# A change to a kernel

A Trainium2 kernel in Tile. Each change is traced through the code before it is run; then its result is given, and at the end why.

## The inputs

From the reference program:

~~~python
D_MODEL = 1024
BATCH = 1
SEQ = 512
DEPTH = 1
ATTN_HEADS = D_MODEL // 256
ATTN_HEAD_DIM = 64
ATTN_V_DIM = 2 * ATTN_HEAD_DIM
ATTN_QK_WIDTH = ATTN_HEADS * 2 * ATTN_HEAD_DIM
ATTN_V_WIDTH = ATTN_HEADS * ATTN_V_DIM
Q_BLOCK = 128
NEG_INF = -1e30
REL_BUCKETS = 32
REL_MAX_DISTANCE = 128
SSM_GROUP_CH = 16
SSM_WIDTH = D_MODEL // 2
SSM_GROUPS = SSM_WIDTH // SSM_GROUP_CH
SSM_STATE = 64
SSM_DT_MIN = 1e-3
SSM_DT_MAX = 1e-1
SSM_EIG_MAX_RE = -1e-4
N_BRANCHES = 2
SPLIT_Q = ATTN_QK_WIDTH
SPLIT_K = SPLIT_Q + ATTN_QK_WIDTH
SPLIT_V = SPLIT_K + ATTN_V_WIDTH
SPLIT_U = SPLIT_V + SSM_WIDTH
IN_WIDTH = SPLIT_U + N_BRANCHES * D_MODEL
MOE_GROUPS = 4
MOE_EXPERTS_PER_GROUP = 8
MOE_EXPERTS = MOE_GROUPS * MOE_EXPERTS_PER_GROUP
MOE_TOP_K = 2
MOE_D_FF = D_MODEL // 2
MOE_BLOCK = 256
NORM_EPS = 1e-6
SUBLN_EPS = 1e-5
kernel_name = 'hybrid_diffattn_s5_hiermoe_block'
~~~

The reference program's inputs, by name, type and shape:

~~~text
x: float32 [1, 512, 1024]
c: float32 [1, 1024]
w_ada: float32 [1, 1024, 6144]
b_ada: float32 [1, 6144]
norm1_g: float32 [1, 1024]
w_in: float32 [1, 1024, 4096]
rel_bias: float32 [32, 4]
lambda_q1: float32 [1, 64]
lambda_k1: float32 [1, 64]
lambda_q2: float32 [1, 64]
lambda_k2: float32 [1, 64]
subln_g: float32 [1, 128]
ssm_lambda_re: float32 [1, 32, 64]
ssm_lambda_im: float32 [1, 32, 64]
ssm_log_step: float32 [1, 32]
ssm_b_re: float32 [1, 32, 64, 16]
ssm_b_im: float32 [1, 32, 64, 16]
ssm_c_re: float32 [1, 32, 16, 64]
ssm_c_im: float32 [1, 32, 16, 64]
ssm_d: float32 [1, 32, 16]
w_glu: float32 [1, 512, 1024]
w_proj_attn: float32 [1, 512, 1024]
w_proj_ssm: float32 [1, 512, 1024]
w_out: float32 [1, 1024, 1024]
norm2_g: float32 [1, 1024]
w_router_group: float32 [1, 1024, 4]
b_router_group: float32 [1, 4]
w_router_expert: float32 [1, 4, 1024, 8]
b_router_expert: float32 [1, 4, 8]
w_expert_in: float32 [1, 32, 1024, 1024]
w_expert_out: float32 [1, 32, 512, 1024]
final_g: float32 [1024]
~~~

## The kernel

This version passes the check below. Parts that the changes do not touch are left out, as marked.

~~~python
import math
from contextlib import ExitStack
import concourse.bass as bass
import concourse.tile as tile
from concourse import mybir
from concourse._compat import with_exitstack
F32 = mybir.dt.float32
F32R = mybir.dt.float32r
BF16 = mybir.dt.bfloat16
I32 = mybir.dt.int32
AF = mybir.ActivationFunctionType
OP = mybir.AluOpType
AX = mybir.AxisListType
PSUM = bass.MemoryType.PSUM
DRAM = bass.MemoryType.DRAM
T, D = 512, 1024
KC = D // 128
NT = T // 128
NE = 32
CAP = 64
H = 4
NST = 16
MAGIC = 12582912.0
TWO_PI = 2.0 * math.pi
# ... lines 25 to 28 left out
LAMBDA_INIT = 0.8 - 0.6 * math.exp(-0.3 * 0)
SUBLN_EPS = 1e-5
LN2_HI = 0.693359375
LN2_LO = math.log(2.0) - LN2_HI
NWS = 4
NWH = 4
RING = 16
COL = {"c": 0, "bada": 8, "g1": 24, "subg": 32, "lre": 33, "lim": 49, "ls": 65, "dsk": 81, "ident": 85, "sel": 213}
NCOL = 217
CST = {"iota": 0, "ustr": 512, "tri": 640, "tri4": 704, "i64": 720, "tok": 784}
NCST = 792
def _ap(t, off, pat):
    a = t[:] if not isinstance(t, bass.AP) else t
    return bass.AP(tensor=a.tensor, offset=a.offset + off, ap=pat)
@with_exitstack
def hybrid_block(ctx: ExitStack, tc: tile.TileContext, x, cols, cst, ada_a, ada_b, b_rows, bc_rows, lamv, relb,
                 onehot, units, rw, rb, bpad, cpad, w_ein, w_eout, out, dbg=None):
    nc = tc.nc
    V, S, G, TE = nc.vector, nc.scalar, nc.gpsimd, nc.tensor
    dbg = dbg or {}
    def dump(name, t):
        if name in dbg:
            nc.sync.dma_start(dbg[name], t)
    per = ctx.enter_context(tc.tile_pool(name="per", bufs=1))
    psum = ctx.enter_context(tc.tile_pool(name="psum", bufs=1, space=PSUM))
    dram = ctx.enter_context(tc.tile_pool(name="dram", bufs=1, space=DRAM))
    def bank(i, shape=(128, 512), name=None):
        return psum.tile(list(shape), F32, tag=f"b{i}", name=name or f"bank{i}")
    p1 = ExitStack()
    late = p1.enter_context(tc.tile_pool(name="late", bufs=1))
    early = p1.enter_context(tc.tile_pool(name="early", bufs=1))
    mid = p1.enter_context(tc.tile_pool(name="mid", bufs=1))
    def t1(tag, shape, dt=F32, name=None):
        pool = late if tag[:-1] == "tmp" else mid if tag[:-1] in ("BT", "CT", "sgA", "xs") else early
        return pool.tile(list(shape), dt, tag=tag, name=name or tag)
    def tt(o, a, b, op, eng=None):
        (eng or V).tensor_tensor(o, a, b, op=op)
    def ts(o, a, s1, op0, s2=None, op1=None, eng=None):
        (eng or V).tensor_scalar(o, a, s1, s2, op0=op0, **({"op1": op1} if op1 is not None else {}))
    def stt(o, a, s, b, op0, op1, **k):
        V.scalar_tensor_tensor(o, a, s, b, op0=op0, op1=op1, **k)
    def f32(a):
        return a.bitcast(F32)
    colt = per.tile([128, NCOL], F32, name="colt")
    nc.sync.dma_start(colt, cols)
    xs = [per.tile([128, D], F32, name=f"X{i}", tag=f"X{i}") for i in range(NT)]
    for i in range(NT):
        nc.sync.dma_start(xs[i], x[i * 128:(i + 1) * 128, :])
    cstt = per.tile([128, NCST], F32, name="cstt")
# ... lines 78 to 80 left out
    def col(name, n=1, off=0):
        return colt[:, COL[name] + off:COL[name] + off + n]
    def const(name, v, dt=F32, shape=(128, 1)):
        t = per.tile(list(shape), dt, name=name)
        V.memset(t, v)
        return t
    eps6 = const("eps6", 1e-6)
    halfpi = const("halfpi", math.pi / 2)
    NU = 52
    wu, wst = {}, {}
    def load(u):
        if u not in wst:
            if u < 48:
                wst[u] = late.tile([128, 1024], F32, tag="WS", bufs=NWS, name=f"ws{u}")
            else:
                wst[u] = per.tile([128, 1024], F32, tag=f"HH{u - 48}", name=f"ws{u}")
            nc.sync.dma_start(wst[u], units[u])
    def unit(u):
        if u in wu:
            return wu[u]
        load(u)
        st = wst[u]
        hi = mid.tile([128, 1024], F32R, tag="WH", bufs=NWH, name=f"wh{u}")
        lo = mid.tile([128, 1024], F32R, tag="WL", bufs=NWH, name=f"wl{u}")
        S.activation(hi, st, AF.Copy)
        tt(lo, st, f32(hi), OP.subtract)
        wu[u] = [(hi[:, 512 * q:512 * q + 512], lo[:, 512 * q:512 * q + 512]) for q in range(2)]
        return wu[u]
    def ahead(u):
        for v in range(u, min(u + 2, NU)):
            unit(v)
    def blk(b, n=1):
        if b % 8 == 0:
            ahead(b // 8)
        hi, lo = unit(b // 8)[(b % 8) // 4]
        o = 128 * (b % 4)
        return hi[:, o:o + 128 * n], lo[:, o:o + 128 * n]
    def mm3(o, w, xx, start, stop, w_first=True):
        wh, wl = w
        xh, xl = xx
        prs = ((wh, xh), (wh, xl), (wl, xh))
        for i, (a, b) in enumerate(prs):
            if not w_first:
                a, b = b, a
            TE.matmul(o, a, b, start=start and i == 0, stop=stop and i == 2)
    def mm3x(o, st, mv, start, stop):
        (sh, sl), (mh, ml) = st, mv
        for i, (a, b) in enumerate(((sh, mh), (sh, ml), (sl, mh))):
            TE.matmul(o, a, b, start=start and i == 0, stop=stop and i == 2)
    cact = early.tile([128, KC], F32, name="cact")
    S.activation(cact, col("c", 8), AF.Silu)
    c32 = early.tile([128, KC, 32], F32, name="c32")
    V.tensor_copy(c32, cact[:, :, None].to_broadcast([128, KC, 32]))
    def sl(t, i):
        return t[:, i]
    def pair(shape=(128, 2, 512), name="pair"):
        return psum.tile(list(shape), F32, tag="b23", name=name)
    def two(i, name):
        if i == 0:
            return [bank(0, name=name), bank(1, name=name)]
        t = pair(name=name)
        return [t[:, 0], t[:, 1]]
    prm = early.tile([128, 32, NST], F32, name="prm")
    names = ("lr", "st", "mag", "ang", "k", "r", "ar", "sn", "cs", "are", "aim", "fh", "fl", "f2h", "f2l", "den", "nr",
             "cor", "coi", "t0", "t1", "mag2", "a2r", "a2i", "er", "ei", "nei")
    P_ = {n: prm[:, i] for i, n in enumerate(names)}
    lre, lim, lst = col("lre", NST), col("lim", NST), col("ls", NST)
    ki = early.tile([128, NST], I32, name="ki")
    def exp_(o, v, k, r):
        ts(r, v, -87.0, OP.max, 88.0, OP.min)
        ts(k, r, 1.0 / math.log(2.0), OP.mult, MAGIC, OP.add)
        ts(k, k, -MAGIC, OP.add)
        stt(r, k, -LN2_HI, r, OP.mult, OP.add)
        stt(r, k, -LN2_LO, r, OP.mult, OP.add)
        ts(o, r, 1.0 / 5040, OP.mult)
        for f in (720, 120, 24, 6, 2, 1):
            stt(o, o, 1.0 / f, r, OP.add, OP.mult)
        ts(ki, k, 127.0, OP.add)
        ts(ki, ki, 23, OP.logical_shift_left)
        stt(o, o, 1.0, ki.bitcast(F32), OP.add, OP.mult)
    def params_a():
        p = P_
        ts(p["lr"], lre, -1e-4, OP.min)
        exp_(p["st"], lst, p["k"], p["t1"])
        tt(p["t0"], p["lr"], p["st"], OP.mult)
        exp_(p["mag"], p["t0"], p["k"], p["t1"])
        tt(p["ang"], lim, p["st"], OP.mult)
    def params_b():
        p = P_
        src = p["ang"]
        for _ in range(2):
# ... lines 172 to 176 left out
            src = p["r"]
        ts(p["r"], p["r"], 3.1415925, OP.min, -3.1415925, OP.max)
        stt(p["ar"], p["r"], -1.0, p["r"], OP.mult, OP.max)
        S.activation(p["sn"], p["r"], AF.Sin)
        S.activation(p["cs"], p["ar"], AF.Sin, bias=halfpi, scale=-1.0)
# ... lines 182 to 210 left out
    def w32(a):
        return a[:, :, None].to_broadcast([128, NST, 32])
    def v32(a):
        return a.rearrange("p (t h) -> p t h", h=32)
    def rsqrt(o, v, tmp):
        ts(o.bitcast(I32), v.bitcast(I32), -0.5, OP.mult, 1597463007.0, OP.add)
        for _ in range(3):
            stt(tmp, o, -0.5, v, OP.mult, OP.mult)
            tt(tmp, tmp, o, OP.mult)
            stt(o, tmp, 1.5, o, OP.add, OP.mult)
    st4 = per.tile([128, 4, NT], F32, name="st4")
# ... lines 222 to 224 left out
        S.activation(scr, xs[i], AF.Square, accum_out=st4[:, 0, i:i + 1])
# ... lines 226 to 232 left out
    tx = [late.tile([128, 512], F32, tag="mag", bufs=2, name="tx") for i in range(2)]
    BT = [t1(f"BT{i}", [128, 2, 4, 128], name=f"BT{i}") for i in range(2)]
    CT = [t1(f"CT{i}", [128, 2, NST, 32], name=f"CT{i}") for i in range(2)]
    G0 = early.tile([128, 4, 32], F32, name="G0")
    def cmul(o_re, o_im, a_re, a_im, b_re, b_im, tmp):
        tt(o_re, a_re, b_re, OP.mult)
        tt(tmp, a_im, b_im, OP.mult)
        tt(o_re, o_re, tmp, OP.subtract)
        tt(o_im, a_re, b_im, OP.mult)
        tt(tmp, a_im, b_re, OP.mult)
        tt(o_im, o_im, tmp, OP.add)
    def load_bc():
        nc.sync.dma_start(bp, bpad)
        nc.sync.dma_start(CT[0].rearrange("p r t h -> p r (t h)"), cpad)
    def setup_b():
        cmul(v32(bb[0]), v32(bb[1]), w32(P_["cor"]), w32(P_["coi"]), v32(bp[:, 0]), v32(bp[:, 1]), v32(tx[0]))
        cmul(v32(abb[0]), v32(abb[1]), w32(P_["are"]), w32(P_["aim"]), v32(bb[0]), v32(bb[1]), v32(tx[0]))
    def setup_t():
        for i, e in enumerate((bb, abb)):
            for ri in range(2):
                ps = bank(6, name="bt")
                for c in range(4):
                    TE.transpose(ps[:, c * 128:(c + 1) * 128], e[ri][:, c * 128:(c + 1) * 128], ident)
                S.copy(BT[i][:, ri].rearrange("p c s -> p (c s)"), ps)
    def setup_c():
# ... lines 258 to 260 left out
        ts(c0[:, 1], c0[:, 1], -1.0, OP.mult)
        ps = bank(6, (128, 4, 32), name="g0")
        for c in range(4):
            for j in range(4):
                for ri in range(2):
                    t_ = 4 * c + j
                    TE.matmul(ps[32 * j:32 * j + 32, c], bb[ri][:, 32 * t_:32 * t_ + 32], c0[:, ri, t_], start=ri == 0,
                              stop=ri == 1, skip_group_check=True)
        S.copy(G0, ps)
    cosT, sinT, magT = [None] * 4, [None] * 4, [None] * 4
    def bT(a, c):
        return a[:, 4 * c:4 * c + 4][:, :, None].to_broadcast([128, 4, 128])
    def table(c):
# ... lines 274 to 285 left out
        S.activation(sinT[c], ph, AF.Sin, scale=6.283185)
        stt(kk, ph, -1.0, ph, OP.mult, OP.max)
        S.activation(cosT[c], kk, AF.Sin, bias=halfpi, scale=-TWO_PI)
        s4 = slice(4 * c, 4 * c + 4)
        cmul(P_["er"][:, s4], P_["ei"][:, s4], P_["a2r"][:, s4], P_["a2i"][:, s4], cosT[c][:, :, 127], sinT[c][:, :, 127],
             P_["t0"][:, s4])
    hh = [per.tile([128, 2, T], F32R, tag=f"HH{k}", name=f"hh{k}") for k in range(4)]
    hl = [per.tile([128, 2, T], F32R, tag=f"HL{k}", name=f"hl{k}") for k in range(4)]
    def hT(k):
        return hh[k // 2][:, k % 2], hl[k // 2][:, k % 2]
    ADA_TAGS = [["sgA0", "sgA1", "xs0", "xs1"], [("k0", "k1"), ("k2", "k3"), ("v0", "v1"), ("v2", "v3")],
                [("q0", "q1"), ("q2", "q3"), ("cos2", "sin2"), ("cos3", "sin3")], ["sgA0", "sgA1", "xs0", "xs1"]]
    au = {}
    def load_ada(cc):
        for i in range(4):
            tg = ADA_TAGS[cc][i]
            src_ = ada_a[4 * cc + i]
            if isinstance(tg, str):
                a = t1(tg, [128, 4, 256], name=f"ada{cc}{i}")
                nc.sync.dma_start(a, src_)
                au[cc, i] = [a[:, k] for k in range(4)]
            else:
                au[cc, i] = []
                for h_ in range(2):
# ... lines 310 to 322 left out
    gsc = early.tile([128, 4, 2, 2], F32, name="gsc")
    def mod_quarter(cc):
        mv = bank(6, (128, 132), name="mv")
        for k in range(KC):
            for j in range(2):
                for piece in range(2):
                    o = 32 * (2 * j + piece)
                    TE.matmul(mv[o:o + 32, :128], c32[:, k], au[cc, 2 * piece + k // 4][k % 4][:, 128 * j:128 * j + 128],
                              start=k == 0, stop=k == KC - 1, skip_group_check=True)
        row = early.tile([128, 128], F32, tag="mrow", name="mrow")
        S.copy(row, mv[:, :128])
        cp = mv[:, 128:132]
        TE.matmul(cp, row, col("sel", 4), start=True, stop=True)
        g, s_ = gsc[:, cc, 0], gsc[:, cc, 1]
        tt(g, cp[:, 0:4:2], col("bada", 2, 2 * cc), OP.add)
# ... lines 338 to 340 left out
    def xpose_x(k):
        xTp[k] = bank(7, name="xT")
        for i in range(NT):
            TE.transpose(xTp[k][:, i * 128:(i + 1) * 128], xs[i][:, k * 128:(k + 1) * 128], ident)
    def make_h(k):
        g = gsc[:, k // 2, 0, k % 2:k % 2 + 1]
        s_ = gsc[:, k // 2, 1, k % 2:k % 2 + 1]
        hf = late.tile([128, T], F32, tag="hf", bufs=2, name="hf")
        S.activation(hT(k)[0], xTp[k], AF.Identity, scale=g, bias=s_)
        S.activation(hf, xTp[k], AF.Identity, scale=g, bias=s_)
        tt(hT(k)[1], hf, f32(hT(k)[0]), OP.subtract)
    acc = two(0, "acc0") + two(1, "acc2") + [bank(m, name=f"acc{m}") for m in (4, 5)]
    def group0(k):
        for m in range(6):
            mm3(acc[m], blk(6 * k + m), hT(k), k == 0, k == KC - 1)
# ... lines 356 to 373 left out
    for c in range(4):
        t = t1(f"u{c}", [128, T])
        S.copy(t, acc[c])
        uT.append(t)
    qT, kT, vt = [None] * 4, [None] * 4, [None] * 4
    def q_evac(h, ps):
        qT[h] = t1(f"q{h}", [128, T])
        S.activation(qT[h], ps, AF.Copy, scale=0.125)
    q_evac(0, acc[4])
    q_evac(1, acc[5])
    dump("u", uT[0])
    dump("q", qT[0])
    flip = [0]
    def abank(name="acc"):
        flip[0] ^= 1
        return bank(flip[0], name=name)
    def in_chunk(b0):
        ps = abank()
        for k in range(KC):
            mm3(ps, blk(b0 + k), hT(k), k == 0, k == KC - 1)
            tick()
        return ps
    def do_qk(m):
        ps = in_chunk(48 + 8 * m)
        if m < 2:
            q_evac(2 + m, ps)
        else:
            kT[m - 2] = t1(f"k{m - 2}", [128, T], name=f"kT{m - 2}")
            S.copy(kT[m - 2], ps)
    def do_v():
        ps = [bank(b, name="vps") for b in (0, 1, 5, 6)]
        for k in range(KC):
            xh, xl = hT(k)
            vw = blk(96 + 4 * k, 4)
            for i in range(NT):
                tk = slice(i * 128, (i + 1) * 128)
                mm3x(ps[i], (xh[:, tk], xl[:, tk]), vw, k == 0, k == KC - 1)
                tick()
        for i in range(NT):
            vt[i] = t1(f"v{i}", [128, T], name=f"vt{i}")
            S.copy(vt[i], ps[i])
    SGS = ["BT0", "BT1", "CT0", "CT1"]
    SGA = ["sgA0", "sgA1", "xs0", "xs1"]
    thA, thS = [None] * 4, [None] * 4
    def do_gate(br, m):
        lst_, tg = ((thA, SGA[m // 2]), (thS, SGS[m // 2]))[br]
        ps = in_chunk(128 + 64 * br + 8 * m)
        if m % 2 == 0:
            lst_[m // 2] = t1(tg, [128, 2, T], name=f"th{br}{m}")
        S.activation(lst_[m // 2][:, m % 2], ps, AF.Tanh, scale=0.5)
    ygh, ygl = [None] * 4, [None] * 4
    def sh4(a, jj):
        return a[:, 2 * jj:2 * jj + 2, None].to_broadcast([128, 2, 2, 128])
    def ssm_rotate(c, zz, jj):
        zr, zi = zz
        bu = pair((128, 2, 2, 256), "bu")
        for j2 in range(2):
            j = 2 * jj + j2
            u2 = uT[c][32 * j:32 * j + 32].rearrange("p (n two) -> p n two", two=2)
            for ri in range(2):
                for par in range(2):
                    TE.matmul(bu[:, j2, ri], BT[1 - par][32 * j:32 * j + 32, ri, c], u2[:, :, par], start=par == 0,
                              stop=par == 1)
        m12 = t1("tmp0", [128, 2, 2, 2, 128], name="m12")
        m34 = t1("tmp1", [128, 2, 2, 2, 128], name="m34")
        cs, sn = sh4(cosT[c], jj), sh4(sinT[c], jj)
        r4, i4 = (bu[:, :, ri].rearrange("p j (a b) -> p j a b", a=2) for ri in range(2))
        tt(m12[:, 0], r4, cs, OP.mult)
        tt(m12[:, 1], i4, sn, OP.mult)
        tt(m34[:, 0], i4, cs, OP.mult)
        tt(m34[:, 1], r4, sn, OP.mult)
        tt(zr[:, :, 2 * jj:2 * jj + 2].rearrange("p a j b -> p j a b"), m12[:, 0], m12[:, 1], OP.add)
        tt(zi[:, :, 2 * jj:2 * jj + 2].rearrange("p a j b -> p j a b"), m34[:, 0], m34[:, 1], OP.subtract)
    def ssm_mag(c):
        mg = late.tile([128, 4, 128], F32, tag="mag", bufs=2, name="mag")
        V.tensor_copy(mg, bT(P_["mag2"], c))
        V.memset(mg[:, :, 0:1], 0.0)
        return mg
    def ssm_scan(c, zz, mg, a):
        zr, zi = zz
        s4 = slice(4 * c, 4 * c + 4)
        er, ei = P_["er"][:, s4], P_["ei"][:, s4]
        mgf = mg.rearrange("p j b -> p (j b)")
        if a:
            it = early.tile([128, 4, 4], F32, tag="inj", bufs=2, name="inj")
            lr_, li_ = zr[:, 0, :, 127], zi[:, 0, :, 127]
            cmul(it[:, 0], it[:, 1], er, ei, lr_, li_, it[:, 2])
            tt(zr[:, 1, :, 0], zr[:, 1, :, 0], it[:, 0], OP.add)
            tt(zi[:, 1, :, 0], zi[:, 1, :, 0], it[:, 1], OP.add)
        for z in zz:
            v = z[:, a].rearrange("p j b -> p (j b)")
            V.tensor_tensor_scan(v, mgf, v, 0.0, op0=OP.mult, op1=OP.add)
    def ssm_back(c, zz, x_, jj):
        m12 = t1("tmp0", [128, 2, 2, 2, 128], name="m12")
        m34 = t1("tmp1", [128, 2, 2, 2, 128], name="m34")
        cs, sn = sh4(cosT[c], jj), sh4(sinT[c], jj)
        r4, i4 = (z[:, :, 2 * jj:2 * jj + 2].rearrange("p a j b -> p j a b") for z in zz)
        tt(m12[:, 0], r4, cs, OP.mult)
        tt(m12[:, 1], i4, sn, OP.mult)
        tt(m34[:, 0], i4, cs, OP.mult)
        tt(m34[:, 1], r4, sn, OP.mult)
        for o, m, op in ((x_[0], m12, OP.subtract), (x_[1], m34, OP.add)):
            tt(o[:, 2 * jj:2 * jj + 2, 1:257].rearrange("p j (a b) -> p j a b", a=2), m[:, 0], m[:, 1], op)
    def ssm_states():
        x_ = [t1(f"xs{i}", [128, 4, 257], name="xri"[0:1] + "ri"[i]) for i in range(2)]
        for t in x_:
            V.memset(t[:, :, 0:1], 0.0)
        return x_
    def ssm_y(c, x_):
        yp = bank(4, (128, 2, 256), "yp")
        for ri in range(2):
            for j in range(4):
                TE.matmul(yp[32 * j:32 * j + 32, 1], CT[0][:, ri, 4 * c + j], x_[ri][:, j, 1:257], start=ri == 0,
                          stop=ri == 1, skip_group_check=True)
        for ri in range(3):
            for j in range(4):
                if ri < 2:
                    TE.matmul(yp[32 * j:32 * j + 32, 0], CT[1][:, ri, 4 * c + j], x_[ri][:, j, 0:256], start=ri == 0,
                              stop=False, skip_group_check=True)
                else:
                    TE.matmul(yp[32 * j:32 * j + 32, 0], G0[32 * j:32 * j + 32, c], uT[c][32 * j:32 * j + 32, 0:512:2],
                              start=False, stop=True, skip_group_check=True)
        f = late.tile([128, T], F32, tag="hf", bufs=2, name="yf")
        u2 = uT[c].rearrange("p (n two) -> p two n", two=2)
        stt(f.rearrange("p (n two) -> p two n", two=2), u2, col("dsk", 1, c), yp, OP.mult, OP.add)
        dump(f"ys5{c}", f)
        S.activation(f, f, AF.Gelu_apprx_tanh)
        ygh[c] = t1(f"u{c}", [128, T], F32R, name=f"ygh{c}")
        ygl[c] = t1(f"cos{c}", [128, T], F32R, name=f"ygl{c}")
        S.copy(ygh[c], f)
        tt(ygl[c], f, f32(ygh[c]), OP.subtract)
    def ztiles(c):
        o = 2 * (c % 2)
        return [per.tile([128, 2, 4, 128], F32, tag=f"X{o + i}", name=f"z{i}") for i in range(2)]
    def ssm_steps():
        zz, xx = {0: ztiles(0)}, {}
        ssm_rotate(0, zz[0], 0)
        yield
        ssm_rotate(0, zz[0], 1)
        yield
        table(1)
        yield
        for c in range(4):
            mg = ssm_mag(c)
            ssm_scan(c, zz[c], mg, 0)
            yield
            ssm_scan(c, zz[c], mg, 1)
            yield
            if c:
                ssm_y(c - 1, xx[c - 1])
                bias_load(c - 1)
                yield
            if c + 2 < 4:
                table(c + 2)
                yield
            if c + 1 < 4:
                zz[c + 1] = ztiles(c + 1)
                ssm_rotate(c + 1, zz[c + 1], 0)
                yield
            xx[c] = ssm_states()
            ssm_back(c, zz[c], xx[c], 0)
            yield
            if c + 1 < 4:
                ssm_rotate(c + 1, zz[c + 1], 1)
                yield
            ssm_back(c, zz[c], xx[c], 1)
            yield
        ssm_y(3, xx[3])
        bias_load(3)
        yield
    mrd = dram.tile([4, D], F32, name="mrd")
    mvb = {}
    AD_TAGS = ["sgA0", "sgA1", "AD0"]
    def ada_unit(i):
        r, k = i // 8, i % 8
        if k == 0:
            mvb[r] = bank(7, (128, 256), name="mvb")
        st = t1(AD_TAGS[i % 3], [128, 1024], name="adaw")
        nc.sync.dma_start(st, ada_b[i])
        for j in range(4):
            TE.matmul(mvb[r][32 * j:32 * j + 32], c32[:, k], st[:, 256 * j:256 * j + 256], start=k == 0, stop=k == KC - 1,
                      skip_group_check=True)
        if k == 7:
            mr = early.tile([128, 256], F32, tag="mr", name="mr")
            nc.sync.dma_start(mr, _ap(b_rows, r * D, [[256, 4], [0, 32], [1, 256]]))
            tt(mr, mvb[r], mr, OP.add)
            nc.sync.dma_start(mrd[r:r + 1].rearrange("o (j n) -> (o j) n", j=4), mr[0:128:32])
    oht = late.tile([33, 640], F32, tag="WS", bufs=NWS, name="oht")
    rbt = early.tile([33, H], F32, name="rbt")
    nc.sync.dma_start(oht, onehot)
    nc.sync.dma_start(rbt, relb)
    lamt = early.tile([128, 4, 64], F32, name="lamt")
    nc.sync.dma_start(lamt, _ap(lamv, 0, [[0, 128], [64, 4], [1, 64]]))
    tv = late.tile([4, 640], F32, tag="WS", bufs=NWS, name="tv")
    for j in range(2):
        ps = bank(5 + j, (4, 320), "tvp")
        TE.matmul(ps, rbt, oht[:, 320 * j:320 * j + 320], start=True, stop=True)
        S.copy(tv[:, 320 * j:320 * j + 320], ps)
    tvd = dram.tile([4, 640], F32, name="tvd")
    nc.sync.dma_start(tvd, tv)
    bsd = dram.tile([H, 128, T], F32, name="bsd")
    nc.sync.dma_start(bsd, _ap(tvd, 127, [[640, H], [-1, 128], [1, T]]))
    Bt = {}
    def bias_load(h):
        Bt[h] = t1(f"sin{h}", [128, T], name=f"B{h}")
        nc.sync.dma_start(Bt[h], bsd[h])
    lmt = per.tile([128, 8], F32, name="lmt")
    for j in range(2):
        V.tensor_tensor_reduce(lamt[:, 2 * j], lamt[:, 2 * j], lamt[:, 2 * j + 1], 1.0, 0.0, OP.mult, OP.add,
                               lmt[:, j:j + 1])
    S.activation(lmt[:, 2:4], lmt[:, 0:2], AF.Exp)
    stt(lmt[:, 4:5], lmt[:, 2:3], LAMBDA_INIT, lmt[:, 3:4], OP.add, OP.subtract)
    nlam = lmt[:, 5:6]
    ts(nlam, lmt[:, 4:5], -1.0, OP.mult)
    g08 = lmt[:, 6:7]
    ts(g08, col("subg"), 1.0 - LAMBDA_INIT, OP.mult)
    NSTEP, NSSM, NADA = 112, 31, 84
    steps = ssm_steps()
    done = [0]
    def tick():
        n = done[0]
        done[0] += 1
        if n >= NSTEP:
            return
        if (n + 1) * NSSM // NSTEP > n * NSSM // NSTEP:
            next(steps, None)
        if n < NADA and (n + 1) * 32 // NADA > n * 32 // NADA:
            ada_unit(n * 32 // NADA)
    for m in range(6):
        do_qk(m)
    do_v()
    for m in range(4):
        do_gate(0, m)
    for _ in steps:
        pass
    yah, yal = [None] * 4, [None] * 4
    def attn(h):
        r0 = early.tile([128, 4 * NT], F32, tag="r0", bufs=2, name="r0")
        pv = bank(4, (128, NT, 128), "pv")
        of = late.tile([128, NT, 128], F32, tag="mag", bufs=2, name="of")
        for qb in range(NT):
            n = 128 * (qb + 1)
            pp = per.tile([128, 2, T], F32, tag=f"X{qb}", name="pp")
            sm = early.tile([128, 8], F32, tag="sm", bufs=4, name="sm")
            ps2 = pair(name="sc") if qb % 2 else None
            for m in range(2):
                ps = ps2[:, m] if qb % 2 else bank(5 + m, name="sc")
                r = slice(64 * m, 64 * m + 64)
                TE.matmul(ps[:, :n], qT[h][r, 128 * qb:128 * qb + 128], kT[h][r, :n], start=True, stop=True)
                V.tensor_tensor_reduce(pp[:, m, :n], ps[:, :n], Bt[h][:, T - n:], 1.0, -3e38, OP.add, OP.max,
                                       sm[:, m:m + 1])
            ts(sm[:, 2:4], sm[:, 0:2], -1.0, OP.mult)
            for m in range(2):
                S.activation(pp[:, m, :n], pp[:, m, :n], AF.Exp, bias=sm[:, 2 + m:3 + m], accum_out=sm[:, 4 + m:5 + m])
            V.reciprocal(sm[:, 6:8], sm[:, 4:6])
            V.tensor_copy(r0[:, qb:qb + 1], sm[:, 6:7])
            stt(sm[:, 7:8], sm[:, 4:5], sm[:, 7:8], nlam, OP.mult, OP.mult)
            stt(pp[:, 0, :n], pp[:, 1, :n], sm[:, 7:8], pp[:, 0, :n], OP.mult, OP.add)
            tp = bank(7, (128, 4, 128), "wtp")
            for kb in range(qb + 1):
                TE.transpose(tp[:, kb], pp[:, 0, 128 * kb:128 * kb + 128], ident)
            wT = t1(f"tmp{qb % 2}", [128, NT, 128], name="wT")
            S.copy(wT[:, :qb + 1], tp[:, :qb + 1])
            for kb in range(qb + 1):
                TE.matmul(pv[:, qb], wT[:, kb], vt[kb][:, 128 * h:128 * h + 128], start=kb == 0, stop=kb == qb)
            S.activation(of[:, qb], pv[:, qb], AF.Square, scale=r0[:, qb:qb + 1], accum_out=r0[:, 4 + qb:5 + qb])
        ts(r0[:, 4:8], r0[:, 4:8], 1.0 / 128, OP.mult, SUBLN_EPS, OP.add)
        rsqrt(r0[:, 8:12], r0[:, 4:8], r0[:, 12:16])
        tt(r0[:, 8:12], r0[:, 8:12], r0[:, 0:4], OP.mult)
        tp = bank(7, (128, NT, 128), "otp")
        for qb in range(NT):
            ts(of[:, qb], pv[:, qb], r0[:, 8 + qb:9 + qb], OP.mult)
            TE.transpose(tp[:, qb], of[:, qb], ident)
        f = late.tile([128, T], F32, tag="hf", bufs=2, name="of")
        yah[h] = t1(f"q{h}", [128, T], F32R, name=f"yah{h}")
        yal[h] = t1(f"k{h}", [128, T], F32R, name=f"yal{h}")
        tpf = tp.rearrange("p a b -> p (a b)")
        S.activation(yah[h], tpf, AF.Copy, scale=g08)
        ts(f, tpf, g08, OP.mult)
        dump(f"o{h}", f)
        tt(yal[h], f, f32(yah[h]), OP.subtract)
    fill = [(0, m) for m in range(4, 8)] + [(1, m) for m in range(8)]
    for h in range(H):
        attn(h)
        for br, m in fill[3 * h:3 * h + 3]:
            do_gate(br, m)
    xs = [per.tile([128, D], F32, name=f"x1_{i}", tag=f"X{i}") for i in range(NT)]
    for i in range(NT):
        nc.sync.dma_start(xs[i], x[i * 128:(i + 1) * 128, :])
    ysh, ysl = [None] * 4, [None] * 4
    for i in range(4):
        pl, pg = two(i % 2, "plg")
        for k in range(4):
            mm3(pl, blk(256 + 8 * i + k), (ygh[k], ygl[k]), k == 0, k == 3)
        for k in range(4):
            mm3(pg, blk(256 + 8 * i + 4 + k), (ygh[k], ygl[k]), k == 0, k == 3)
        th = late.tile([128, T], F32, tag="mag", bufs=2, name="thg")
        S.activation(th, pg, AF.Tanh, scale=0.5)
        f = late.tile([128, T], F32, tag="hf", bufs=2, name="ysf")
        stt(f, th, 1.0, pl, OP.add, OP.mult)
        dump(f"ysf{i}", f)
        ysh[i] = t1(f"v{i}", [128, T], F32R, name=f"ysh{i}")
        ysl[i] = t1(f"sin{i}", [128, T], F32R, name=f"ysl{i}")
        S.copy(ysh[i], f)
        tt(ysl[i], f, f32(ysh[i]), OP.subtract)
    gate1 = t1("tmp0", [128, D], name="gate1")
    g2s = t1("tmp1", [128, D], name="g2s")
    sh2 = [late.tile([128, T], F32, tag="mag", bufs=2, name=f"sh2{i}") for i in range(2)]
    gate2 = per.tile([128, D], F32, name="gate2")
    g2row = late.tile([128, D], F32, tag="WS", bufs=NWS, name="g2row")
    nc.sync.dma_start(g2row, _ap(bc_rows, 0, [[0, 128], [1, D]]))
    nc.sync.dma_start(gate1, _ap(mrd, 0, [[0, 128], [1, D]]))
    for q in range(2):
        nc.sync.dma_start(sh2[q], _ap(mrd, D + T * q, [[0, 128], [1, T]]))
    nc.sync.dma_start(g2s, _ap(mrd, 2 * D, [[0, 128], [1, D]]))
    nc.sync.dma_start(gate2, _ap(mrd, 3 * D, [[0, 128], [1, D]]))
    ts(gate1, gate1, 0.5, OP.mult)
    stt(g2s, g2s, 1.0, g2row, OP.add, OP.mult)
    mh, ml = [None] * 4, [None] * 4
    for i in range(4):
        m2s = []
        for m in (2 * i, 2 * i + 1):
            pA, pS = two(m % 2, "pAS")
            for k in range(4):
                mm3(pA, blk(288 + 8 * m + k), (yah[k], yal[k]), k == 0, k == 3)
            for k in range(4):
                mm3(pS, blk(288 + 8 * m + 4 + k), (ysh[k], ysl[k]), k == 0, k == 3)
            a = t1(f"u{m % 2}", [128, T], name="ma")
            b = t1(f"u{2 + m % 2}", [128, T], name="mb")
            m2 = t1(f"cos{m % 4}", [128, T], name="m2")
            stt(a, thA[i][:, m % 2], 1.0, pA, OP.add, OP.mult)
            stt(b, thS[i][:, m % 2], 1.0, pS, OP.add, OP.mult)
            stt(m2, b, 0.5, a, OP.mult, OP.add)
            dump(f"m2_{m}", m2)
            m2s.append(m2)
        mh[i] = t1(SGA[i], [128, 2, T], F32R, name=f"mh{i}")
        ml[i] = t1(SGS[i], [128, 2, T], F32R, name=f"ml{i}")
        for j in range(2):
            S.copy(mh[i][:, j], m2s[j])
            tt(ml[i][:, j], m2s[j], f32(mh[i][:, j]), OP.subtract)
    rwt = late.tile([128, KC, 36], F32, name="rwt")
    nc.sync.dma_start(rwt, rw)
    crow = late.tile([128, 36], F32, name="crow")
    nc.sync.dma_start(crow, _ap(rb, 0, [[0, 128], [1, 36]]))
    ubf = late.tile([128, 128], BF16, name="ubf")
    V.tensor_copy(ubf, cstt[:, CST["ustr"]:CST["ustr"] + 128])
    obf = per.tile([128, 128], BF16, name="obf")
    V.memset(obf, 1.0)
    Msum = [per.tile([128, NE], BF16, name=f"Ms{i}") for i in range(NT)]
    Rm = per.tile([128, NT, NE], F32, name="Rm")
    Rk = per.tile([128, NT, NE], F32, name="Rk")
    Cw = per.tile([128, NT, NE], F32, name="Cw")
    cwt = per.tile([128, NT, NE // 2, 6], F32R, name="cwt")
    nx = per.tile([128, NT, 8], F32, name="nx")
    La = late.tile([128, NT, 36], F32, name="La")
    rk32 = late.tile([128, NT, 4, 8], F32, name="rk32")
    rk4 = late.tile([128, NT, 4], F32, name="rk4")
    oga = late.tile([128, NT, 4], F32, name="oga")
    Ma = late.tile([128, NT, 4, 8], BF16, name="Ma")
    tri8 = cstt[:, CST["tri"]:CST["tri"] + 64].rearrange("p (i j) -> p i j", j=8)
    tri4 = cstt[:, CST["tri4"]:CST["tri4"] + 16].rearrange("p (i j) -> p i j", j=4)
    h2h, h2l, h2f, xg_ = ([None] * NT for _ in range(4))
    def n_(i, j):
        return nx[:, i, j:j + 1]
    def inv_norm(i, s_):
        v, y, t = n_(i, 4), n_(i, 5), n_(i, 6)
        S.activation(t, s_, AF.Sqrt, bias=eps6, scale=1.0 / D)
        ts(v, s_, 1.0 / D, OP.mult, 1e-6, OP.add)
        V.reciprocal(y, t)
        stt(t, y, -0.5, v, OP.mult, OP.mult)
        tt(t, t, y, OP.mult)
        stt(n_(i, 7), t, 1.5, y, OP.add, OP.mult)
        return n_(i, 7)
    def rank_of(rk, v, n, g, tri):
        sh_ = [128, g, n, n]
        gt = late.tile([128, g, n, n], BF16, tag=f"gt{n}", bufs=1, name="gt")
        eq = late.tile([128, g, n, n], BF16, tag=f"eq{n}", bufs=1, name="eq")
        vj, vi = v[:, :, None, :].to_broadcast(sh_), v[:, :, :, None].to_broadcast(sh_)
        tt(gt, vj, vi, OP.is_gt)
        tt(eq, vj, vi, OP.is_equal)
        tt(eq, eq, tri[:, None].to_broadcast(sh_), OP.mult)
        tt(gt, gt, eq, OP.add)
        V.tensor_reduce(rk, gt, axis=AX.X, op=OP.add)
    def x1_part(i, hf_, ps):
        cs = slice(512 * hf_, 512 * hf_ + 512)
        t = late.tile([128, T], F32, tag="hf", bufs=2, name="pg")
        tt(t, ps, gate1[:, cs], OP.mult)
        tt(xs[i][:, cs], xs[i][:, cs], t, OP.add)
        if hf_ == 0:
            xg_[i] = per.tile([128, D], F32, tag=f"HL{i}", name="xg")
        tt(xg_[i][:, cs], xs[i][:, cs], g2s[:, cs], OP.mult, eng=V if hf_ else G)
        S.activation(t, xs[i][:, cs], AF.Square, accum_out=n_(i, hf_))
    def mtile(k, i):
        tk = slice(128 * i, 128 * i + 128)
        return mh[k // 2][:, k % 2, tk], ml[k // 2][:, k % 2, tk]
    def logits(src_):
        tp = pair((128, KC, 128), "h2tp")
        for k in range(KC):
            TE.transpose(tp[:, k], src_[k // 4][:, 128 * (k % 4):128 * (k % 4) + 128], ident)
        hT_ = late.tile([128, KC, 128], F32, tag="WS", bufs=NWS, name="h2T")
        for q in range(2):
            S.copy(hT_[:, 4 * q:4 * q + 4], tp[:, 4 * q:4 * q + 4])
        lp = bank(7, (128, 36), "lp")
        for k in range(KC):
            TE.matmul(lp, hT_[:, k], rwt[:, k], start=k == 0, stop=k == KC - 1)
        return lp
    def stage_a(i):
        ps = bank(i % 2, name="po2")
        for k in range(KC):
            mm3x(ps, mtile(k, i), unit(48 + k // 2)[k % 2], k == 0, k == KC - 1)
        x1_part(i, 1, ps)
        dump(f"x1_{i}", xs[i])
        tt(n_(i, 2), n_(i, 0), n_(i, 1), OP.add)
        inv_norm(i, n_(i, 2))
    lps = {}
    def stage_b(i):
        lps[i] = logits((xg_[i][:, :512], xg_[i][:, 512:]))
        r_ = n_(i, 7)
        h2f[i] = late.tile([128, D], F32, tag="WS", bufs=NWS, name="h2f")
        for q in range(2):
            cs = slice(512 * q, 512 * q + 512)
            stt(h2f[i][:, cs], xg_[i][:, cs], r_, sh2[q], OP.mult, OP.add)
    P0 = late.tile([128, NT, 2, CAP], F32R, name="P0")
    xg0 = [bank(4 + q, name="xg") for q in range(2)]
    def stage_c(i):
        L = La[:, i]
        stt(L, lps[i], n_(i, 7), crow, OP.mult, OP.add)
        dump(f"lg{i}", L)
        rank_of(rk32[:, i], L[:, 4:36].rearrange("p (g e) -> p g e", e=8), 8, 4, tri8)
        rank_of(rk4[:, i:i + 1], L[:, None, 0:4], 4, 1, tri4)
        ts(oga[:, i], rk4[:, i], 0.0, OP.is_equal)
        ogb = oga[:, i][:, :, None].to_broadcast([128, 4, 8])
        stt(Ma[:, i], rk32[:, i], 2.0, ogb, OP.is_lt, OP.mult)
        M = Ma[:, i].rearrange("p g e -> p (g e)")
        rp = bank(6, (128, NE), "rp")
        TE.matmul(rp, ubf, M, start=True, stop=i == 0)
        if i:
            TE.matmul(rp, obf, Msum[i - 1], start=False, stop=True)
        stt(Rm[:, i], M, -1000.0, rp, OP.mult, OP.add)
        tt(P0[:, i], i64[:, None, :].to_broadcast([128, 2, CAP]), Rm[:, i, 0:2, None].to_broadcast([128, 2, CAP]),
           OP.is_equal)
        if i:
            tt(Msum[i], Msum[i - 1], M, OP.add)
        else:
            V.tensor_copy(Msum[i], M)
        S.copy(Rk[:, i], rp)
        h2h[i] = per.tile([128, D], F32R, tag=f"HH{i}", name=f"h2h{i}")
        S.copy(h2h[i], h2f[i])
        h2l[i] = per.tile([128, D], F32R, tag=f"HL{i}", name=f"h2l{i}")
        tt(h2l[i], h2f[i], f32(h2h[i]), OP.subtract, eng=V if i == 3 else G)
        xg_mm(xg0, P0, i)
    def xg_mm(xg, P, i):
        l = P[:, i].rearrange("p a b -> p (a b)")
        for q in range(2):
            for w, hx in enumerate((h2h, h2l)):
                TE.matmul(xg[q], l, hx[i][:, 512 * q:512 * q + 512], start=i == 0 and w == 0, stop=i == NT - 1 and w == 1)
    def weights():
        zz = late.tile([128, 8, NT], F32, name="zz")
        lg, le = La[:, :, 0:4], La[:, :, 4:36]
        e4 = late.tile([128, NT, 4], F32, name="e4")
        o1 = late.tile([128, NT, 32], F32, tag="o1", name="o1")
        o2 = late.tile([128, NT, 32], F32, tag="o2", name="o2")
        pr = late.tile([128, 4, 4, 32], F32, tag="hf", bufs=2, name="pr")
        def z3(j, n):
            return zz[:, j][:, :, None].to_broadcast([128, NT, n])
        V.tensor_reduce(zz[:, 0], lg, axis=AX.X, op=OP.max)
        tt(e4, lg, z3(0, 4), OP.subtract)
        S.activation(e4, e4, AF.Exp)
        ogb = oga[:, :, :, None].to_broadcast([128, NT, 4, 8])
        stt(o1.rearrange("p t (g e) -> p t g e", e=8), rk32, 0.0, ogb, OP.is_equal, OP.mult)
        tt(o2, Ma.rearrange("p t g e -> p t (g e)"), o1, OP.subtract)
        tt(pr[:, 0], le, o1, OP.mult)
        tt(pr[:, 1], le, o2, OP.mult)
        V.tensor_reduce(zz[:, 1], e4, axis=AX.X, op=OP.add)
        V.tensor_reduce(zz[:, 2], pr[:, 0], axis=AX.X, op=OP.add)
        V.tensor_reduce(zz[:, 3], pr[:, 1], axis=AX.X, op=OP.add)
        tt(zz[:, 4], zz[:, 3], zz[:, 2], OP.subtract)
        S.activation(zz[:, 4], zz[:, 4], AF.Exp)
        stt(zz[:, 5], zz[:, 4], 1.0, zz[:, 1], OP.add, OP.mult)
        V.reciprocal(zz[:, 6], zz[:, 5])
        tt(zz[:, 7], zz[:, 6], zz[:, 4], OP.mult)
        tt(o1, o1, z3(6, 32), OP.mult)
        tt(o2, o2, z3(7, 32), OP.mult)
        tt(Cw, o1, o2, OP.add)
        c4 = Cw.rearrange("p t (q e) -> p t q e", e=2)
        hi = cwt[:, :, :, 0:4:2]
        V.tensor_copy(hi, c4)
        tt(cwt[:, :, :, 1:4:2], c4, f32(hi), OP.subtract)
        V.tensor_copy(cwt[:, :, :, 4:6], cstt[:, CST["tok"]:CST["tok"] + 2 * NT].rearrange("p (t b) -> p t b", b=2)[
            :, :, None, :].to_broadcast([128, NT, NE // 2, 2]))
    po = two(0, "po") + two(1, "po")
    for k in range(KC):
        if k % 2 == 0:
# ... lines 867 to 887 left out
    weights()
    cnt = bank(6, (128, NE), "cnt")
    TE.matmul(cnt, obf, Msum[NT - 1], start=True, stop=True)
    cf = per.tile([128, 2], F32, name="cf")
    V.tensor_reduce(cf[:, 0:1], cnt, axis=AX.X, op=OP.max)
    ci = per.tile([128, 1], I32, name="ci")
    V.tensor_copy(ci, cf[:, 0:1])
# ... lines 895 to 897 left out
    p2 = ctx.enter_context(tc.tile_pool(name="p2", bufs=1, reuse_waits="tile"))
    p2r = ctx.enter_context(tc.tile_pool(name="p2r", bufs=1, reuse_waits="tile"))
    NP = NE // 2
    ring = {}
    nring = [0]
    def slot(name):
        nring[0] += 1
        return p2r.tile([128, 2, D], F32, tag=f"r{nring[0] % RING}", name=name)
    def fetch(p):
        if p >= NP or p in ring:
            return
        r = []
        for q in range(6):
            for e in range(2):
                t = slot(f"w{p}_{q}_{e}")
                src_ = w_ein[2 * p + e, 256 * q:256 * q + 256] if q < 4 else w_eout[2 * p + e, 256 * (q - 4):256 * (q - 3)]
                nc.sync.dma_start(t, src_.rearrange("(k p) f -> p k f", p=128))
                r.append(t)
        ring[p] = r
    disp = {}
    def xpose(dst, src_, n, b):
        for q in range(0, n, 4):
            tp = bank(b + (q // 4) % 2, (128, 4, 128), "xtp")
            for k in range(4):
                TE.transpose(tp[:, k], src_[:, 128 * (q + k):128 * (q + k) + 128], ident)
            (S.copy if q else V.tensor_copy)(dst[:, q:q + 4], tp)
    def dispatch(p):
        if p:
            P = p2.tile([128, NT, 2, CAP], F32R, tag="P", name="P")
            tt(P, i64[:, None, None, :].to_broadcast([128, NT, 2, CAP]),
               Rm[:, :, 2 * p:2 * p + 2, None].to_broadcast([128, NT, 2, CAP]), OP.is_equal)
            xg = [bank(4 + q, name="xg") for q in range(2)]
            for i in range(NT):
                xg_mm(xg, P, i)
        else:
            P, xg = P0, xg0
        ix = bank(6, (128, 6), "ix")
        for i in range(NT):
            TE.matmul(ix, P[:, i].rearrange("p a b -> p (a b)"), cwt[:, i, p], start=i == 0, stop=i == NT - 1)
        xsb = p2.tile([128, D], F32, tag="xsb", name="xsb")
        for q in range(2):
            (S.copy if q else V.tensor_copy)(xsb[:, 512 * q:512 * q + 512], xg[q])
        ws = p2.tile([128, 8], F32, tag="ws", bufs=3, name="ws")
        V.tensor_copy(ws[:, 0:6], ix)
# ... lines 942 to 945 left out
        PT = p2.tile([128, T], F32R, tag="PT", bufs=2, name="PT")
        ts(PT, iota, ws[:, 7:8], OP.is_equal)
        xT = p2.tile([128, KC, 128], F32, tag="xT", bufs=2, name="xT")
        xpose(xT, xsb, KC, 6)
        disp[p] = (xT, ws, PT)
    def act(hid):
        a = p2.tile([128, 512], F32, tag="sa", name="sa")
        S.activation(a, hid[0], AF.Silu)
        tt(a, a, hid[1], OP.mult)
        hT_ = p2.tile([128, 4, 128], F32, tag="hT", name="hT")
        xpose(hT_, a, 4, 7)
        return hT_
    def combine(p, yb, then=None):
        xT, ws, PT = disp[p]
        ys = []
        for q in range(2):
            cs = slice(512 * q, 512 * q + 512)
            yf = p2.tile([128, 512], F32, tag="yf", bufs=2, name="yf")
            stt(yf, yb[q], ws[:, 6:7], gate2[:, cs], OP.mult, OP.mult)
            yh = p2.tile([128, 512], F32R, tag="yh", bufs=2, name="yh")
            yl = p2.tile([128, 512], F32R, tag="yl", bufs=2, name="yl")
            S.copy(yh, yf)
            tt(yl, yf, f32(yh), OP.subtract)
            ys.append((yh, yl))
        for i, q in [(i, q) for i in range(NT) for q in range(2)] if then else [(i, q) for q in range(2) for i in range(NT)]:
            cs = slice(512 * q, 512 * q + 512)
            ps = bank(4 + (i + (q if then else 0)) % 2, name="cb")
            for w in range(2):
                TE.matmul(ps, PT[:, 128 * i:128 * i + 128], ys[q][w], start=w == 0, stop=w == 1)
# ... lines 975 to 977 left out
    def overflow():
        cov = p2.tile([128, NT, NE], F32, tag="cov", name="cov")
        ts(cov, Rk, float(CAP), OP.is_ge)
        tt(cov, cov, Cw, OP.mult)
        covd = dram.tile([NE, 128, NT], F32, name="covd")
        for i in range(NT):
            nc.sync.dma_start(covd[:, :, i].rearrange("e p -> p e"), cov[:, i])
        with tc.For_i(0, NE) as e:
            cv = p2.tile([128, NT], F32, tag="cv", name="cv")
            nc.sync.dma_start(cv, covd[bass.ds(e, 1)].rearrange("e p t -> p (e t)"))
            for i in range(NT):
                xsb = p2.tile([128, D], F32, tag="xsb", name="oxs")
                tt(xsb, f32(h2h[i]), f32(h2l[i]), OP.add)
                xT = p2.tile([128, KC, 128], F32, tag="xT", bufs=2, name="oxT")
                xpose(xT, xsb, KC, 6)
                hid = [bank(q, name="ohid") for q in range(2)]
                for kq in range(4):
                    w = slot("ow")
# ... lines 996 to 1000 left out
                hT_ = act(hid)
                yb = [bank(4 + q, name="oyb") for q in range(2)]
                for fq in range(2):
                    w = slot("ow")
# ... lines 1005 to 1009 left out
                for q in range(2):
                    cs = slice(512 * q, 512 * q + 512)
                    yf = p2.tile([128, 512], F32, tag="yf", bufs=2, name="oyf")
                    stt(yf, yb[q], cv[:, i:i + 1], gate2[:, cs], OP.mult, OP.mult)
                    tt(xs[i][:, cs], xs[i][:, cs], yf, OP.add)
    p2r.tile([128, 2, D], F32, tag="r0", name="low")
# ... lines 1016 to 1020 left out
    for p in range(NP):
        fetch(p)
        fetch(p + 1)
        xT = disp[p][0]
        hid = [bank(q, name="hid") for q in range(2)]
        for k in range(KC):
            for q in range(2):
                for e in range(2):
                    TE.matmul(hid[q][64 * e:64 * e + 64], xT[:, k, 64 * e:64 * e + 64],
                              ring[p][2 * (k // 2) + e][:, k % 2, 512 * q:512 * q + 512], start=k == 0, stop=k == KC - 1,
                              skip_group_check=True)
        if pend is not None:
            combine(*pend)
# ... lines 1034 to 1036 left out
        if p == NP - 1:
            ov = nc.values_load(ci[0:1, 0:1], min_val=0, max_val=2 * T)
            with tc.If(ov > CAP):
                overflow()
        yb = two(1, "yb")
        for f in range(4):
            for q in range(2):
                for e in range(2):
                    TE.matmul(yb[q][64 * e:64 * e + 64], hT_[:, f, 64 * e:64 * e + 64],
                              ring[p][8 + 2 * (f // 2) + e][:, f % 2, 512 * q:512 * q + 512], start=f == 0, stop=f == 3,
                              skip_group_check=True)
        pend = (p, yb)
    fg = slot("fg")[:, 0]
    nc.sync.dma_start(fg, _ap(bc_rows, D, [[0, 128], [1, D]]))
    def finish(i):
        fo = slot("fo")
        S.activation(fo[:, 1], xs[i], AF.Square, accum_out=n_(i, 2))
        r_ = inv_norm(i, n_(i, 2))
        stt(fo[:, 0], xs[i], r_, fg, OP.mult, OP.mult)
        nc.sync.dma_start(out[128 * i:128 * i + 128, :], fo[:, 0])
    combine(*pend, then=finish)
_INS = []
def _layout(inputs):
# ... lines 1060 to 1062 left out
    L = {}
# ... lines 1064 to 1066 left out
    def colv(v):
        return v.reshape(-1, 128).T
    def states(v):
        return v.reshape(NST, 2, 64).transpose(1, 2, 0).reshape(128, NST)
# ... lines 1071 to 1081 left out
    L["cst"] = np.concatenate([
        np.tile(iot, (128, 1)), np.triu(np.ones((128, 128), f), 1),
        np.tile(np.tril(np.ones((8, 8), f), -1).reshape(1, 64), (128, 1)),
        np.tile(np.tril(np.ones((4, 4), f), -1).reshape(1, 16), (128, 1)), np.tile(iot[:64] - 1000, (128, 1)), tok], 1)
# ... lines 1086 to 1104 left out
    def kblocks(m):
        return [m[:, :, 128 * j:128 * j + 128].transpose(0, 1, 2) for j in range(m.shape[2] // 128)]
# ... lines 1107 to 1111 left out
    def bym(mat):
        for m in range(mat.shape[2] // 128):
            for kc in range(mat.shape[0]):
                blocks.append(mat[kc, :, 128 * m:128 * m + 128])
# ... lines 1116 to 1154 left out
def kernel(**inputs):
    import numpy as np
    import concourse.bacc as bacc
    from concourse.bass_utils import run_bass_kernel_spmd
    arrays = _layout(inputs)
    nc = bacc.Bacc("TRN2", target_bir_lowering=False, num_devices=1, dynamic_dma_scratch_size=1024)
    args = [nc.dram_tensor(k, a.shape, mybir.dt.from_np(a.dtype), kind="ExternalInput").ap() for k, a in arrays.items()]
    o = nc.dram_tensor("out", (T, D), F32, kind="ExternalOutput").ap()
    with tile.TileContext(nc, schedule_with_timeline_sim=True) as tc:
        hybrid_block(tc, *args, o)
    r = run_bass_kernel_spmd(nc, [arrays], core_ids=[0])
    return r.results[0]["out"].reshape(1, T, D)
~~~

## The check

Each version is built for the chip and then run in the instruction-level simulator with its race detector on. The run must end, and the outputs must be finite and agree with the reference within bounds. A version can fail by a data race, a semaphore race, a deadlock, NaN or inf, wrong values, a read of memory that it has not written, or a refusal by the build. The simulator fills memory that was never written with NaN and refuses most reads of bytes that still belong to an earlier tile. Tile gives a tile its slot at its first write; tiles of one tag take their slots in the order in which the code first writes them, while other ready work may be reordered; a deadlock over slots is found when the kernel is built. The race detector takes semaphore waits and drains, with what follows from them, as order. Queue order serves between TensorE's matmuls and transposes, except in the row-tile case below; on another engine it does not order a compute instruction's write after an earlier compute instruction's read, whatever the distance. It also counts as data races, when nothing orders them, two engines on one PSUM bank and 32-partition quadrant, reads included; two matmuls from different row tiles of one tiling mode into one bank and quadrant; and two Pool instructions in which different Q7 cores both read or both write the same 16 partitions, the cores being counted from each operand's start partition. A wait on an engine's compute instruction covers its earlier compute instructions. Most reads of SBUF or PSUM bytes last written under another tensor's name are refused, padding included.

## Change 1, to the kernel above

~~~diff
--- before.py
+++ after.py
@@ -615,12 +615,12 @@
             n = 128 * (qb + 1)
             pp = per.tile([128, 2, T], F32, tag=f"X{qb}", name="pp")
             sm = early.tile([128, 8], F32, tag="sm", bufs=4, name="sm")
-            ps2 = pair(name="sc") if qb % 2 else None
+            ps2 = bank(5, (128, 2, 256), "sc") if qb < 2 else pair(name="sc")
             for m in range(2):
-                ps = ps2[:, m] if qb % 2 else bank(5 + m, name="sc")
                 r = slice(64 * m, 64 * m + 64)
-                TE.matmul(ps[:, :n], qT[h][r, 128 * qb:128 * qb + 128], kT[h][r, :n], start=True, stop=True)
-                V.tensor_tensor_reduce(pp[:, m, :n], ps[:, :n], Bt[h][:, T - n:], 1.0, -3e38, OP.add, OP.max,
+                TE.matmul(ps2[:, m, :n], qT[h][r, 128 * qb:128 * qb + 128], kT[h][r, :n], start=True, stop=True)
+            for m in range(2):
+                V.tensor_tensor_reduce(pp[:, m, :n], ps2[:, m, :n], Bt[h][:, T - n:], 1.0, -3e38, OP.add, OP.max,
                                        sm[:, m:m + 1])
             ts(sm[:, 2:4], sm[:, 0:2], -1.0, OP.mult)
             for m in range(2):
@@ -640,7 +640,7 @@
         ts(r0[:, 4:8], r0[:, 4:8], 1.0 / 128, OP.mult, SUBLN_EPS, OP.add)
         rsqrt(r0[:, 8:12], r0[:, 4:8], r0[:, 12:16])
         tt(r0[:, 8:12], r0[:, 8:12], r0[:, 0:4], OP.mult)
-        tp = bank(7, (128, NT, 128), "otp")
+        tp = bank(6, (128, NT, 128), "otp")
         for qb in range(NT):
             ts(of[:, qb], pv[:, qb], r0[:, 8 + qb:9 + qb], OP.mult)
             TE.transpose(tp[:, qb], of[:, qb], ident)
@@ -655,8 +655,8 @@
     fill = [(0, m) for m in range(4, 8)] + [(1, m) for m in range(8)]
     for h in range(H):
         attn(h)
-        for br, m in fill[3 * h:3 * h + 3]:
-            do_gate(br, m)
+    for br, m in fill:
+        do_gate(br, m)
     xs = [per.tile([128, D], F32, name=f"x1_{i}", tag=f"X{i}") for i in range(NT)]
     for i in range(NT):
         nc.sync.dma_start(xs[i], x[i * 128:(i + 1) * 128, :])
~~~

### Trace

1. The diff, hunk by hunk.
- Hunk 1: the score tile `ps2` becomes `bank(5, (128, 2, 256), "sc")` (tag `b5`) for `qb` 0 and 1, and `pair` (tag `b23`, two banks) for `qb` 2 and 3. Before, even `qb` used tags `b5` and `b6`, one per `m`, and odd `qb` used `pair`. The `m` loop is split: both matmuls come first, then both `tensor_tensor_reduce`.
- Hunk 2: the tile `otp` moves from tag `b7` to tag `b6`.
- Hunk 3: the twelve `do_gate` calls of `fill` move from three after each `attn(h)` to all after the four heads. This touches tags `b0`, `b1`, `WS`, `WH`, `WL`, `xs0`, `xs1`, `BT0`, `BT1`, `CT0`, `CT1`.

2. Hunk 1, shapes and bytes per partition, with `n = 128 * (qb + 1)`.
- `qb = 0`: n = 128. The tile is 2 × 256 fp32 = 2048 bytes, which is one bank. `m = 0` writes bytes 0..511 and `m = 1` writes bytes 1024..1535.
- `qb = 1`: n = 256. `m = 0` writes bytes 0..1023 and `m = 1` writes bytes 1024..2047. `:n` equals the 256 columns, so it stays in bounds.
- `qb = 2`: n = 384, tile (128, 2, 512). `m = 0` writes bytes 0..1535 in the first bank, `m = 1` writes bytes 2048..3583 in the second.
- `qb = 3`: n = 512. Each `m` fills its own bank.
Every output fits one bank, and tag `b5` already holds (128, 512) fp32 tiles, so PSUM does not grow. The build has no size or bound to refuse here.

3. Row tiles of the two matmuls. The line is `TE.matmul(ps2[:, m, :n], qT[h][r, 128 * qb:128 * qb + 128], kT[h][r, :n], start=True, stop=True)` with `r = slice(64 * m, 64 * m + 64)`. For `m = 0` both operands start at partition 0 and span 64 partitions. For `m = 1` they start at partition 64. The Trainium skill, "TensorE: Matmul & The Clock Gate", states that the row of the tile position follows the start partition of the SBUF operands. The two matmuls are therefore row tiles 0 and 64 of one tiling mode, with K = 64 and M = 128. Each writes all 128 output partitions, so all four quadrants.

4. Do the written-bits spoil values in the shared bank? For `qb < 2` the second `start=True` clears the bits of the whole bank on all quadrants, but not the data. Each matmul is a complete group (`start=True, stop=True`), and nothing accumulates onto the `m = 0` columns afterwards. The reduce reads `ps2[:, m, :n]`, exactly the columns written under the name `sc`. This suspicion closes: no wrong sum and no unwritten read arises from the bits.

5. Is anything ordering the two matmuls of one `qb` when they share a bank? Take `h = 0`, `qb = 0`.
- `m = 0` writes `ps2[:, 0, :128]` from row tile 0. `m = 1` writes `ps2[:, 1, :128]` from row tile 64. Both land in the one bank of tag `b5`, quadrants 0 to 3.
- The Trainium skill, "PSUM — Partial Sum Buffer", states that different row tiles may not access the same bank at once, that software has to synchronise them, and that disjoint columns do not help.
- Tile gives two TensorE instructions queue order only, and the check does not accept queue order across row tiles.
- A wait through another engine would order them. After the split of the loop, the first `V.tensor_tensor_reduce` stands after both matmuls in program order. It waits on them, and neither matmul waits on it.
- The inputs of `m = 1` are `qT[0][64:128]` and `kT[0][64:128]`, written by `q_evac` and `S.copy(kT[m - 2], ps)` long before. Those waits do not follow from the `m = 0` matmul.
- The slot wait for `b5` concerns the previous tile of the tag and says nothing about `m = 0` completing.
No semaphore lies between the two writes. The pair matches the check's rule on two matmuls from different row tiles into one bank and quadrant. It recurs at `qb = 0` and `qb = 1` of every head, 8 times in all.

6. What did the old code have at this place? For even `qb`, `bank(5 + m)` gave each row tile its own live tile, hence its own bank. For odd `qb`, `ps2[:, m]` of `pair` put the row tiles 2048 bytes apart, in separate banks. The change removes that separation for `qb < 2`. For `qb = 2` and `qb = 3` step 2 shows separate banks, so these trips are clear.

7. Slots in hunk 1. `qb = 0` and `qb = 1` use `b5` in turn with one buffer. The second tile waits for the two reduces of the first, which depend only on its matmuls, `Bt[h]`, `pp` and `sm`. The same holds for `b23` at `qb = 2`, 3. Across tiles, the `m = 0` matmul of `qb = 1` waits on the release, which follows the reduces and through them the earlier matmuls. That order is real, and no cycle forms.

8. Hunk 2. Tag `b6` was last used by `vps` in `do_v`, read out by `S.copy(vt[i], ps[i])`, and `attn` no longer uses it for scores. `otp` is 4 × 128 fp32 = 2048 bytes. Four transposes with 128-partition inputs write it. `S.activation(yah[h], tpf, ...)` and `ts(f, tpf, g08, OP.mult)` then read it from two engines, and Tile serialises same-bank pairs of two engines within one tensor. The next head's `otp`, and later `rp` and `cnt`, wait for its release. This hunk adds no fault.

9. Hunk 3. Gates (0, 4..7) write `thA[2]`, `thA[3]` under `xs0`, `xs1`, whose earlier tiles were last read by `ssm_y(3, xx[3])`, traced before `attn`. Gates (1, 0..7) take `BT0`, `BT1`, `CT0`, `CT1`, last read by `ssm_rotate` and `ssm_y`. Blocks run 160..191, then 192..255, in the same order as before, so the first writes under `WS`, `WH`, `WL` keep their sequence. `attn` uses none of these tags, nor `b0`, `b1`. `tick()` has counted 48 + 32 + 32 = 112 = `NSTEP` by then and returns at once. The readers `thA[i]`, `thS[i]` come later in the merge loop. The move changes timing only.

10. Weighing. Hunks 2 and 3 close, and so do the bounds, bits and slots of hunk 1. One fault remains: the unordered pair of row-tile matmuls into the bank of `b5`, present on every schedule and first met at `h = 0`, `qb = 0`. The printed lines show no operand that the hardware rules forbid at build. The forecast is that the race detector reports a PSUM bank conflict between those two matmuls, a data race.

Verdict before the run: it fails with a data race (chance of passing: 4 in 100).

### Result

The version failed with a data race.

~~~text
PsumBankConflict: PSUM bank conflict (core 0): PE WRITE(sc_1957) and the earlier PE WRITE(sc_1957) both use PSUM bank 5, partitions 0-31, and nothing orders them: the earlier instruction is PE instruction #947 and engine PE is only synchronized with PE instructions through #878. PSUM collision: two Tensor Engine matmuls from different row tiles (stationary operands at SBUF partitions 0 and 64, tiling mode 64x128) write the same PSUM bank quadrant (partitions 0-127 and 0-127) without ordering. The PE array runs different row tiles of one tiling mode concurrently; on trn2 this is NRT error 1004 (PSUM_COLLISION) at 4 or more fp32 columns per matmul and silently wrong sums at 1-2 columns.
Prior Instruction I-1958 :  PE Matmult out=[dt.float32@sc_1957_set:[[512, 128], [1, 128]]] in=[dt.float32@kT0_1062_set:[[512, 64], [1, 128]], dt.float32@q0_786_set:[[512, 64], [1, 128]]] start_tensor_calc=True stop_tensor_calc=True tile_size=(64, 128) tile_position=(0, 0) 
Current Instruction I-1959 :  PE Matmult out=[dt.float32@sc_1957_set+256:[[512, 128], [1, 128]]] in=[dt.float32@kT0_1062_set+32768:[[512, 64], [1, 128]], dt.float32@q0_786_set+32768:[[512, 64], [1, 128]]] start_tensor_calc=True stop_tensor_calc=True tile_size=(64, 128) tile_position=(64, 0)  update:S[PE_49]+=2
~~~

## Trying a fix

Step 5 found this fault: I-1958 and I-1959 are the `m = 0` and `m = 1` matmuls, tile positions (0, 0) and (64, 0), sharing bank 5 at columns 0 and 256. Separate banks are one repair; `bank(5 + m)` keeps `b0`, `b1` and `pair` out of it.

~~~diff
--- before.py
+++ after.py
@@ -616,10 +616,10 @@
             pp = per.tile([128, 2, T], F32, tag=f"X{qb}", name="pp")
             sm = early.tile([128, 8], F32, tag="sm", bufs=4, name="sm")
-            ps2 = bank(5, (128, 2, 256), "sc") if qb < 2 else pair(name="sc")
+            ps2 = [bank(5 + j, name="sc") for j in range(2)] if qb < 2 else two(1, "sc")
             for m in range(2):
                 r = slice(64 * m, 64 * m + 64)
-                TE.matmul(ps2[:, m, :n], qT[h][r, 128 * qb:128 * qb + 128], kT[h][r, :n], start=True, stop=True)
+                TE.matmul(ps2[m][:, :n], qT[h][r, 128 * qb:128 * qb + 128], kT[h][r, :n], start=True, stop=True)
             for m in range(2):
-                V.tensor_tensor_reduce(pp[:, m, :n], ps2[:, m, :n], Bt[h][:, T - n:], 1.0, -3e38, OP.add, OP.max,
+                V.tensor_tensor_reduce(pp[:, m, :n], ps2[m][:, :n], Bt[h][:, T - n:], 1.0, -3e38, OP.add, OP.max,
                                        sm[:, m:m + 1])
             ts(sm[:, 2:4], sm[:, 0:2], -1.0, OP.mult)
~~~

Each row tile now writes its own bank: tags `b5` and `b6` for `qb` 0 and 1, the two banks of `pair` for 2 and 3. PSUM stays at eight banks. The new risk is `b6`, shared by scores and `otp`: `otp` waits for the reduces, and the next head's scores wait for the reads of `otp`. Both waits point backwards in program order, so no cycle is expected. The split loops, `otp` on `b6` and the late gates remain. Chance of passing: 91 in 100.

The patched version passed the check.

The run confirms that separate banks clear the reported collision and that all three hunks together, `otp` in `b6` included, pass the check; the patched version was not run on a chip. The patch cures the fault. Separate banks are not the only repair, as the try says: a semaphore wait between the two matmuls would also order them. The patch gives up the one-bank packing for `qb < 2`, and puts scores back on `b6`, where the next head's `m = 1` scores must wait for the reads of `otp`. No hunk was tested alone.

## Why change 1 failed

The rule: matmuls from different row tiles of one tiling mode must not write one PSUM bank and quadrant without a wait or an explicit drain between them, disjoint columns included. The message and the Trainium skill, "PSUM — Partial Sum Buffer", both state it. Before the change, `bank(5 + m, name="sc")` and the two banks of `pair` kept the row tiles apart.

A chip would be harmed: both sources give error 1004 from 4 fp32 columns per matmul, and these write 128 or 256 (not run on a chip).

The trace in hindsight. Step 5 decided it, on step 3's row tiles and step 2's bytes. The message confirms the pair, the trip `h = 0`, `qb = 0`, and that nothing ordered the two writes.

The patched version keeps the split loop, `otp` in bank 6 and the moved gates, and it passes. That bears out the outcomes of steps 8 and 9 in the simulator, for the hunks together. Step 8's remark that `attn` no longer uses `b6` for scores describes the change as made; in the patched version scores and `otp` take turns on that tag. The trace named no second fault, and the run showed none.

To carry over. When a change puts two matmul outputs into one PSUM bank, compare the start partitions of their SBUF operands. If they are different row tiles of one tiling mode and write a quadrant in common, they need separate banks, or a wait or an explicit drain between them; disjoint columns and queue order do not suffice.
